# A change to a kernel

A Trainium2 kernel in raw Bass. Each change is traced through the code before it is run; then its result is given, and at the end why.

## The inputs

From the reference program:

~~~python
D_MODEL = 1024
BATCH = 1
SEQ = 256
DEPTH = 1
HEAD_DIM = 64
MIX_WIDTH = D_MODEL
RWKV_WIDTH = MIX_WIDTH // 2
MOBA_WIDTH = MIX_WIDTH - RWKV_WIDTH
RWKV_HEADS = RWKV_WIDTH // HEAD_DIM
MOBA_HEADS = MOBA_WIDTH // HEAD_DIM
DECAY_LORA = max(32, int(round(1.8 * D_MODEL ** 0.5 / 32)) * 32)
AAA_LORA = max(32, int(round(1.8 * D_MODEL ** 0.5 / 32)) * 32)
GATE_LORA = max(32, int(round(0.6 * D_MODEL ** 0.8 / 32)) * 32)
RWKV_LN_EPS = 64e-5
RWKV_PROJ = 3 * RWKV_WIDTH + DECAY_LORA + AAA_LORA + GATE_LORA
MOBA_PROJ = 3 * MOBA_WIDTH
IN_COLS = RWKV_PROJ + MOBA_PROJ
MOBA_BLOCK = 256
MOBA_TOPK = 3
MOBA_QUERY_CHUNK = 16
N_EXPERTS = 32
TOP_K = 4
D_FF = D_MODEL
SWIGLU_LIMIT = 7.0
SWIGLU_ALPHA = 1.702
EXPERT_ROWS = 128
NORM_EPS = 1e-6
N_MIXERS = 2
N_MEM = 256
MEM_HEADS = 4
MEM_HD = 64
SB_HEADS = 12
SB_HD = 64
SB_BLOCK = 128
HG_HEADS = 6
HG_DK = 128
HG_DV = 128
HG_CHUNK = 64
D_FF_2 = 4 * D_MODEL
D_MIX = SB_HEADS * SB_HD + MEM_HEADS * MEM_HD
LN_EPS = 1e-5
def setup_inputs(seed=0):
    out = dict(first_inputs(seed))
    for name, value in second_inputs(seed + 1).items():
        if name != "x":
            out[name + "_2"] = value
    return out
def setup_inputs(seed=0):
    import zlib
    import numpy as np
    out = dict(_drawn_inputs(seed))
    spreads = {}
    factors = {'norm1_g': 3.438,
     'rwkv_w_up': 8.0,
     'rwkv_k_k': 25.269,
     'rwkv_k_a': 3.539,
     'rwkv_ln_g': 18.589,
     'rwkv_ln_b': 45.591,
     'q_norm_g': 8.0,
     'k_norm_g': 8.0,
     'b_router': 30.878,
     'b_gate_up': 62.231,
     'b_down': 64.0,
     'ln_ffn_b_2': 2.782,
     'norm2_g': 4.894}
    for name, (base, spread) in spreads.items():
        noise = np.random.default_rng([zlib.crc32(name.encode()), seed]).standard_normal(out[name].shape)
        drawn = base * np.exp(spread * noise) if base else spread * noise
        out[name] = __import__('jax').numpy.asarray(drawn.astype(out[name].dtype))
    for name, factor in factors.items():
        out[name] = (out[name] * factor).astype(out[name].dtype)
    return out
~~~

## The kernel

This version passes the check below. Parts that the changes do not touch are left out, as marked.

~~~python
from contextlib import ExitStack
import math
import numpy as np
import concourse.bass as bass
from concourse import mybir
F32 = mybir.dt.float32
I32 = mybir.dt.int32
ALU = mybir.AluOpType
ACT = mybir.ActivationFunctionType
AX = mybir.AxisListType
P = 128
D = 1024
T = 256
KT = D // P
TT = T // P
HD = 64
RW = 512
RT = RW // P
# ... lines 19 to 27 left out
ALPHA = 2.0 ** 0.25
CAP = 64
RING = 8
PRO_RING = 4
# ... lines 32 to 39 left out
ROW = {}
_r = 0
for _name, _n in [("b_ada", 48), ("c", 8), ("norm1_g", 8), ("norm2_g", 8), ("mu", 15), ("w0", 4), ("a0", 4),
                  ("k_k", 4), ("k_a", 4), ("r_k", 4), ("ln_g", 4), ("ln_b", 4), ("qn", 1), ("kn", 1)]:
    ROW[_name] = _r
    _r += _n
N_ROWS = _r
ROW2 = {"lnm_g": N_ROWS, "lnm_b": N_ROWS + 8, "lnf_g": N_ROWS + 16, "lnf_b": N_ROWS + 24}
N_ROWS2 = 32
# ... lines 49 to 64 stand in the diff
}
class Chain:
    def __init__(self, eng, sem):
        self.eng, self.sem, self.n = eng, sem, 0
    def add(self, ins):
        self.n += 1
        ins.then_inc(self.sem, 1)
    def wait(self):
        self.eng.wait_ge(self.sem, self.n)
    def link(self, ins):
        self.add(ins)
        self.wait()
def build(nc, a, out):
    ctx = ExitStack()
    with ctx:
        def sb(name, shape, dt=F32):
            return ctx.enter_context(nc.sbuf_tensor(name, shape, dt))
        sems = {}
        def S(name):
            if name not in sems:
                sems[name] = ctx.enter_context(nc.semaphore(name))
            return sems[name]
        passed = {e: 0 for e in MILESTONES}
        def mark(name):
            e = next(e for e in MILESTONES if name in MILESTONES[e])
            assert MILESTONES[e][passed[e]] == name, (e, name)
            passed[e] += 1
            return S(f"{e}_milestones"), 1
        def at(name):
            e = next(e for e in MILESTONES if name in MILESTONES[e])
            return S(f"{e}_milestones"), MILESTONES[e].index(name) + 1
        ring = sb("ring", [P, RING, SLOT])
        ident = sb("ident", [P, P])
        ones = sb("ones", [P, P])
        blk = sb("blk", [P, P])
# ... lines 100 to 106 left out
        vmem = sb("vmem", [P, 2, T])
        sb_neg = sb("sb_neg", [P, 3 * P])
        mask_b = sb("mask_b", [P, 2 * P])
        mask_k = sb("mask_k", [P, 2 * P])
        lvl_c = sb("lvl_c", [P, 6, HD])
# ... lines 112 to 117 stand in the diff
        id4 = sb("id4", [P, E_N])
        mods = sb("mods", [P, 48])
        sc1 = sb("sc1", [P, KT])
        sc2 = sb("sc2", [P, KT])
        sigc = sb("sigc", [P, KT])
        rstd = sb("rstd", [P, T])
        small = sb("small", [P, 64])
# ... lines 125 to 145 left out
        yT = sb("yT", [P, KT, T])
        work = sb("work", [P, 6560])
        psum = ctx.enter_context(nc.psum_tensor("psum", [P, 8, 512], F32))
        def B(i):
            return psum[:, i, :]
        ws = ring[:, PRO_RING:RING, :].rearrange("p a b -> p (a b)")
        def view(base, off, shape):
            n = int(np.prod(shape))
            v = base[:, off:off + n]
            if len(shape) == 1:
                return v
            names = "abcd"[:len(shape)]
            kw = {names[i]: shape[i] for i in range(len(shape))}
            return v.rearrange(f"p ({' '.join(names)}) -> p {' '.join(names)}", **kw)
        hT_f = hT[:, :, :].rearrange("p a b -> p (a b)")
        tok_f = tok[:, :, :].rearrange("p a b -> p (a b)")
        work_f = work[:, :]
# ... lines 163 to 172 left out
        gT = view(ws, 11008, [RT, T])
        q_cum = view(ws, 12032, [RT, T])
        sg = view(ws, 13056, [RT, T])
        kk = view(ws, 14080, [RT, T])
        k2 = view(ws, 15104, [RT, T])
        praw = [view(work_f, 0, [4, T + 1]), view(work_f, 1028, [4, T + 1])]
        qk = view(work_f, 2056, [8, T])
        vm = view(work_f, 4104, [TT, RW])
        s0 = view(work_f, 5128, [RT, HD])
        bonus = view(work_f, 5384, [RT, T])
        lvl = view(ws, 3840, [len(LEVELS), P])
        lvl0n = view(ws, 4736, [P])
        bc16 = view(ws, 3840, [16, HD])
        sc_p = view(work_f, 0, [2, 3 * P])
        pt_p = view(work_f, 768, [2, 3 * P])
        ktr = [view(ws, 0, [8, 2 * P]), view(ws, 12032, [8, 2 * P])]
        atr = [view(ws, 2048, [8, P]), view(ws, 14080, [8, P])]
        y_inv = [view(ws, 3072, [8, HD]), view(work_f, 4096, [8, HD])]
        rr, uu = view(ws, 9984, [8, HD]), view(ws, 10496, [8, HD])
        diag = [view(work_f, 1024 * c, [8, HD]) for c in range(2)]
        off = [view(work_f, 1024 * c + 512, [8, HD]) for c in range(2)]
        bt = [view(work_f, 2048 + 512 * c, [8, HD]) for c in range(2)]
# ... lines 195 to 200 stand in the diff
        b_down = view(work_f, 0, [D])[0:E_N, :]
        silc_t = sb("silc_t", [P, KT, 32])
        silc = silc_t[:, :, :]
        ada_sb = [view(ws, 8192 + 512 * i, [512]) for i in range(2)]
        ada_late = [view(tok_f, 512 * i, [512]) for i in range(2)]
        act = view(work_f, 2048, [4, 2, CAP])
        act_tm = view(work_f, 2560, [512])
        xe = view(work_f, 3072, [4, 2, CAP])
        ended = yT[0:1, 2:8, :].rearrange("p a b -> p (a b)").rearrange("p (g e) -> p g e", g=N_ITEM)
        x_tm = yT[:, 0:2, :].rearrange("p a b -> p (a b)")
        ye = view(work_f, 3584, [512])
        sel = view(work_f, 4096, [TT, CAP])
        selw = view(work_f, 4224, [TT, 2, CAP])
        selT = view(work_f, 4480, [T])
        gt = view(work_f, 4736, [512])
        ut = view(work_f, 5248, [512])
        sgm = view(work_f, 5760, [512])
        one_e = view(work_f, 6272, [CAP])
        bgu = view(hT_f, 0, [512])
        mem_tok = view(ws, 9984, [TT, D])
# ... lines 221 to 235 left out
        def bank2(i):
            return B(i).rearrange("p (a b) -> p a b", a=2)
# ... lines 238 to 242 left out
        def pro_slot(n):
            return (n + 2) % PRO_RING
        def slot8(s, n=512):
            return ring[:, s, 0:KT * n].rearrange("p (k n) -> p k n", k=KT)
# ... lines 247 to 256 left out
        def _(sp_):
            def load(dst, src, sem):
                nc.sync.dma_start(dst, src).then_inc(sem, 16)
            for n in range(N_PRO):
                if n >= PRO_RING:
                    sp_.wait_ge(S("halves_used"), 2 * (n - PRO_RING + 1))
# ... lines 263 to 293 left out
            sp_.wait_ge(*at("y_ready"))
            for m in range(RING):
                if m >= PRO_RING:
                    sp_.wait_ge(S("halves_used"), 2 * (N_PRO - PRO_RING + (m - PRO_RING) + 1))
# ... lines 298 to 358 left out
        def _(g):
# ... lines 360 to 381 left out
            ch.wait()
# ... lines 383 to 407 left out
            ch.wait()
# ... lines 409 to 415 left out
            ch.wait()
# ... lines 417 to 440 left out
        def _(pe):
# ... lines 442 to 460 left out
            def arrived(n):
                pe.wait_ge(S(f"pro_in{pro_slot(n)}"), 16 * (sum(pro_slot(x) == pro_slot(n) for x in range(n + 1))))
            pe.wait_ge(*at("silc_ready"))
            for n in range(5):
                if n < 4:
# ... lines 466 to 469 left out
                    for k in range(KT):
                        q = 32 * (k % 4)
                        last = mm(B([0, 4][n % 2])[q:q + 32, :], silc[:, k, :], w[:, k, :], start=k < 4, stop=k >= 4)
                        if k % 4 == 3:
                            last.then_inc(S("halves_used"), 1)
                if n >= 1:
                    m = n - 1
                    pe.wait_ge(S("ada_copied"), m + 1)
                    if m >= 2:
                        pe.wait_ge(S("ada_summed"), m - 1)
# ... lines 480 to 488 left out
            def proj(n, job):
# ... lines 490 to 492 left out
                for half in range(2):
                    if job >= 4:
                        pe.wait_ge(S("proj_copied"), job - 3)
                    bank = 1 + job % 4
# ... lines 497 to 506 left out
                    last.then_inc(S("halves_used"), 1)
# ... lines 508 to 540 left out
            mm(B(0), blk[:, :], kki[:, 512:1024], start=True, stop=True).then_inc(*mark("kkss"))
            for n in (8, 9):
                if n == 8:
                    pe.wait_ge(*at("g_copied"))
# ... lines 545 to 564 left out
            pe.wait_ge(*at("rk_ready"))
            bon = bonus.rearrange("p m t -> p (m t)")
            mm(B(7), blk[:, :], bon[:, 0:512], start=True, stop=True)
            mm(B(0), blk[:, :], bon[:, 512:1024], start=True, stop=True).then_inc(*mark("bonss"))
# ... lines 569 to 572 left out
            vm_rows(0, range(4, KT)).then_inc(S("halves_used"), 1)
            pe.wait_ge(*at("qk_inv"))
            qk_spread(0, 5)
            qk_spread(2, 6)
            pe.wait_ge(*at("bonus_ready"))
# ... lines 578 to 583 left out
            vm_rows(1, range(4, KT)).then_inc(S("halves_used"), 1)
# ... lines 585 to 591 left out
            pe.wait_ge(*at("biki_ready"))
# ... lines 593 to 597 left out
            last.then_inc(*mark("biki_turned"))
            def mem_kv_part(i):
# ... lines 600 to 612 left out
                if i % 2:
                    last.then_inc(S("halves_used"), 1)
            def ada_product(x, bank):
                n = 8 + x if x < 10 else 10 + x
                arrived(n)
                for k in range(KT):
                    q = 32 * (k % 4)
                    last = mm(B(bank)[q:q + 32, :], silc[:, k, :], slot8(pro_slot(n))[:, k, :],
                              start=k < 4, stop=k >= 4)
                    if k % 4 == 3:
                        last.then_inc(S("halves_used"), 1)
            def ada_turn(x, bank):
                pe.wait_ge(S("ada_copied"), x + 1)
                for j in range(4):
                    last = tr(B(bank)[:, j * P:(j + 1) * P], ada_late[x % 2][:, j * P:(j + 1) * P])
                last.then_inc(S("ada_turned"), 1)
# ... lines 629 to 716 left out
            def wkv_out(c):
                o = B(4)
                for q, par_, m, p0 in heads:
                    h = 2 * m + par_
                    mm(o[p0:p0 + HD, m * P:(m + 1) * P], vtok[:, c, h * HD:(h + 1) * HD], ktr[c][:, q, P:2 * P],
                       start=m == 0, stop=False, skip_group_check=True)
                    if c:
                        mm(o[p0:p0 + HD, m * P:(m + 1) * P], s0[p0:p0 + HD, m, :], kr[p0:p0 + HD, m, 1, 1, :],
                           start=False, stop=False, skip_group_check=True)
                if c == 0:
                    for q, par_, m, p0 in heads:
# ... lines 728 to 733 stand in the diff
                else:
                    pe.wait_ge(S("s0_ready"), 1)
                for q, par_, m, p0 in heads:
                    h = 2 * m + par_
                    o = B(2 + par_)[:, m * HD:(m + 1) * HD]
                    last = mm(o, ktr[c][:, q, 0:P], vtok[:, c, h * HD:(h + 1) * HD], start=True, stop=c == 0)
                    if c:
                        last = mm(o, kr[p0:p0 + HD, m, 1, 0, :], s0[p0:p0 + HD, m, :], start=False, stop=True)
                last.then_inc(S("r_done"), 1)
# ... lines 743 to 751 stand in the diff
                    for a0 in (0, HD):
# ... lines 753 to 758 stand in the diff
                for q in range(8):
                    last = mm(B(1)[HD:P, q * HD:(q + 1) * HD], off[c][0:HD, q, :], uu[0:HD, q, :],
                              start=True, stop=True)
                last.then_inc(S("w_done"), 1)
# ... lines 763 to 768 left out
                if c == 0:
                    for q, par_, m, p0 in heads:
                        h = 2 * m + par_
                        last = mm(B(6)[p0:p0 + HD, m * HD:(m + 1) * HD], bitok[:, h * HD:(h + 1) * HD], uu[:, q, :],
                                  start=False, stop=m == RT - 1, skip_group_check=True)
                    last.then_inc(S("send_done"), 1)
                for q, par_, m, p0 in heads:
# ... lines 776 to 816 stand in the diff
            last.then_inc(*mark("x2ss"))
            ada_product(10, 3)
            ada_product(11, 2)
            ada_turn(10, 3)
            ada_turn(11, 2)
            pe.wait_ge(*at("h2_ready"))
# ... lines 823 to 828 left out
            last.then_inc(*mark("logits"))
            for b in range(4):
                for jj in range(2):
                    for i in range(TT):
                        k = 2 * b + jj
                        last = tr(B(4 + b)[:, (i * 2 + jj) * P:(i * 2 + jj + 1) * P], hT[:, k, i * P:(i + 1) * P])
                last.then_inc(S("h2_turned"), 1)
            pe.wait_ge(*at("sel_mask"))
            pe.wait_ge(S("ada_summed"), 12)
# ... lines 838 to 842 left out
            last.then_inc(*mark("ranks"))
# ... lines 844 to 846 left out
            last.then_inc(*mark("wt_turned"))
# ... lines 848 to 867 left out
            def scatter():
                for c in range(4):
                    for h in range(2):
                        m = 4 * h + c
                        last = mm(bank2(4 + m // 2)[:, m % 2, :], ye[CAP * h:CAP * (h + 1), c * P:(c + 1) * P],
                                  selT[CAP * h:CAP * (h + 1), :], start=False, stop=False,
                                  skip_group_check=True)
# ... lines 875 to 969 left out
            def sb_sums(i):
                pe.wait_ge(S("sb_sp"), i + 1)
                for par_ in range(2):
                    b = 2 + 2 * (i % 2) + par_
                    mm(B(b)[:, 0:3 * P], neg_tri[:, :], sp[i % 2][:, par_, 0:3 * P], start=False, stop=False,
                       skip_group_check=True)
                    last = mm(B(b)[:, P:T], neg_ones[:, :], sp[i % 2][:, par_, T:3 * P], start=False, stop=True,
                              skip_group_check=True)
# ... lines 978 to 1154 left out
        def _(ac):
# ... lines 1156 to 1190 left out
            for n, b in enumerate((4, 6)):
                ac.wait_ge(S("x_turned"), b - 3)
                A(xT[:, 2 * (b - 4):2 * (b - 4) + 2, :], bank2(b), ACT.Copy).then_inc(S("xcopy_a"), 1)
                A(hT[:, 2 * (b - 4):2 * (b - 4) + 2, :], bank2(b), ACT.Square).then_inc(S("xsq_a"), 1)
# ... lines 1195 to 1199 left out
            A(rstd[:, :], B(3)[:, 0:T], ACT.Sqrt, bias=small[:, 0:1], scale=1.0 / D).then_inc(S("rs_ready"), 1)
            for n in range(4):
                ac.wait_ge(S("halves_used"), 2 * n + 2)
                if n >= 2:
                    ac.wait_ge(S("ada_turned"), n - 1)
                A(ada_sb[n % 2], B([0, 4][n % 2]), ACT.Copy).then_inc(S("ada_copied"), 1)
# ... lines 1206 to 1211 left out
            def proj_copies(dsts):
                nonlocal job
                for dst in dsts:
                    ac.wait_ge(S("halves_used"), 2 * 4 + job + 1)
# ... lines 1216 to 1232 left out
            for m in range(RT):
                last = A(sg[:, m, :], bank2(5 + m // 2)[:, m % 2, :], ACT.Sigmoid,
                         bias=par[:, ROW["w0"] + m:ROW["w0"] + m + 1])
            last.then_inc(*mark("sg_ready"))
            ac.wait_ge(*at("lora_a"))
            for m in range(RT):
                last = A(aT[:, m, :], bank2([7, 0][m // 2])[:, m % 2, :], ACT.Sigmoid,
                         bias=par[:, ROW["a0"] + m:ROW["a0"] + m + 1])
# ... lines 1241 to 1245 left out
            A(kif, kk, ACT.Square).then_inc(*mark("kksq"))
# ... lines 1247 to 1249 left out
            last.then_inc(*mark("g_copied"))
# ... lines 1251 to 1254 left out
            for j in range(4):
                ac.wait_ge(S("halves_used"), 2 * 4 + job + 1)
                A(qk[:, 2 * j:2 * j + 2, :], bank2(1 + job % 4), ACT.Copy)
                A(yT[:, 2 * j:2 * j + 2, :], bank2(1 + job % 4), ACT.Square).then_inc(S("proj_copied"), 1)
                job += 1
            ac.wait_ge(*at("q_ready"))
            ac.wait_ge(*at("kk_ready"))
# ... lines 1262 to 1265 left out
            A(ki, q4, ACT.Exp, scale=EXP_HALF).then_inc(*mark("decays"))
            ac.wait_ge(*at("fac_arg"))
            A(fac[:, :], fac[:, :], ACT.Exp, scale=-EXP_HALF).then_inc(*mark("fac_ready"))
            ac.wait_ge(*at("qkss"))
            A(rstd[0:16, :], B(5)[0:16, 0:T], ACT.Sqrt, bias=small[0:16, 0:1], scale=1.0 / HD).then_inc(*mark("qk_rs"))
            nc.scalar.preload_act_table_set('natural_log_exp_and_others')
            ac.wait_ge(S("halves_used"), 2 * 10 + 1)
            A(vm[:, 0, :], B(1), ACT.Copy).then_inc(S("proj_copied"), 1)
            def rwkv_tokens():
                ac.wait_ge(S("halves_used"), 2 * 10 + 2)
                A(vm[:, 1, :], B(4), ACT.Copy).then_inc(S("proj_copied"), 1)
                ac.wait_ge(*at("vturned"))
                A(vtok[:, 0, :], B(5), ACT.Copy)
                A(vtok[:, 1, :], B(6), ACT.Copy).then_inc(*mark("vtok_ready"))
                ac.wait_ge(*at("biki_turned"))
                A(bitok, B(3), ACT.Copy, scale=-1.0)
                A(kitok, B(4), ACT.Copy).then_inc(*mark("biki_tok"))
            def ada_copy(x, bank):
                ac.wait_ge(S("halves_used"), 2 * (8 + x if x < 10 else 10 + x) + 2)
                if x >= 6:
                    ac.wait_ge(S("ada_turned"), x - 1)
                A(ada_late[x % 2], B(bank), ACT.Copy).then_inc(S("ada_copied"), 1)
            for i in range(RT):
# ... lines 1289 to 1299 left out
                A(pt_p[:, 0, :], B(3)[:, 0:3 * P], ACT.Copy)
                A(pt_p[:, 1, :], B(4)[:, 0:3 * P], ACT.Copy).then_inc(S("moba_tc"), 1)
                ac.wait_ge(S("moba_o"), i + 1)
                A(yT[:, 4 + i, :], B(5)[:, 0:T], ACT.Copy).then_inc(S("moba_oc"), 1)
                if i % 2:
                    ac.wait_ge(S("halves_used"), 2 * 11 + i // 2 + 1)
                    A((km, vmem)[i // 2][:, :, :], bank2(6), ACT.Copy).then_inc(S("mem_kv"), 1)
            def q8(v, n=8):
                return v.rearrange("p (q t) -> p q t", q=n)
            for c in range(TT):
                ac.wait_ge(S("kk_scores"), c + 1)
                for par_ in range(2):
                    last = A(diag[c][:, 4 * par_:4 * par_ + 4, :], q8(B([0, 6][c] + par_)[:, 0:T], 4), ACT.Copy)
                last.then_inc(S("kk_out"), 1)
                for par_ in range(2):
                    last = A(off[c][0:HD, 4 * par_:4 * par_ + 4, :], q8(B([0, 6][c] + par_)[0:HD, T:2 * T], 4), ACT.Copy)
                last.then_inc(S("kk_out"), 1)
            lv = [(4, 5, 6), (0, 1, 7)]
            for l in range(1, 6):
                for c in range(TT):
                    ac.wait_ge(S(f"bt_used{c}"), l)
# ... lines 1321 to 1352 stand in the diff
            ac.wait_ge(*at("x2ss"))
            A(rstd[:, :], B(0)[:, 0:T], ACT.Sqrt, bias=small[:, 0:1], scale=1.0 / D).then_inc(S("rs_ready"), 1)
            ada_copy(10, 3)
            ada_copy(11, 2)
            ac.wait_ge(S("xn_ready"), 2)
            for k in range(KT):
                last = A(hT[:, k, :], hT[:, k, :], ACT.Identity, bias=mods[:, 24 + k:25 + k], scale=sc2[:, k:k + 1])
            last.then_inc(*mark("h2_ready"))
# ... lines 1361 to 1363 left out
            for b in (0, 2):
                ac.wait_ge(S("h2_turned"), b + 1)
                A(tok[:, :, 2 * b * P:(2 * b + 2) * P], B(4 + b).rearrange("p (i x) -> p i x", i=2),
                  ACT.Copy).then_inc(S("h2tok_a"), 1)
            ac.wait_ge(*at("sel_mask"))
            for i in range(TT):
                last = A(prob[:, i, :], logit[:, i, :], ACT.Exp, bias=small[:, 40 + i:41 + i])
            last.then_inc(*mark("prob_e"))
            def x_out(g):
                ac.wait_ge(S("e_gather"), g)
                A(by_four(x_tm), B(0).rearrange("p (q c) -> p q c", c=4), ACT.Copy).then_inc(S("e_xtm"), 1)
            def xe_out(g):
                ac.wait_ge(S("e_xturn"), g)
                A(xe.rearrange("p c h s -> p (c h s)"), B(0), ACT.Copy).then_inc(S("e_xe"), 1)
# ... lines 1378 to 1383 left out
            with ac.Fori(0, total) as g:
                ac.wait_ge(S("e_gate"), g + 1)
                A(sgm, gt, ACT.Sigmoid, scale=1.702).then_inc(S("e_sig"), 1)
                x_out(g + 2)
                ac.wait_ge(S("e_actturn"), g + 1)
                A(act.rearrange("p c h s -> p (c h s)"), B(3), ACT.Copy).then_inc(S("e_actT"), 1)
                xe_out(g + 2)
                ac.wait_ge(S("e_down"), g * 2 + 2)
                A(ye, B(3), ACT.Copy).then_inc(S("e_ye"), 1)
# ... lines 1393 to 1398 left out
            def lin_a(j, dst, scale):
                ac.wait_ge(S("lin_done"), j + 1)
                A(dst, bank2(j % 2), ACT.Copy, scale=scale).then_inc(S("lin_a"), 1)
            def stay(i):
# ... lines 1403 to 1409 left out
                A(e, e, ACT.Ln, bias=1.0).then_inc(S("sb_ln"), 1)
            def weights(i):
                ac.wait_ge(S("sb_d"), i + 1)
                d = dd[i][:, :, 0:3 * P]
                A(d, d, ACT.Exp).then_inc(S("sb_w"), 1)
            def mem_exp(i):
                ac.wait_ge(S("mem_m"), i + 1)
                for r in range(4):
                    last = A(ms[:, r, :], B(6 + r // 2)[:, (r % 2) * T:(r % 2 + 1) * T], ACT.Exp,
                             bias=small[:, 16 + r:17 + r], accum_out=small[:, 20 + r:21 + r])
                last.then_inc(S("mem_e"), 1)
            def mem_turned_out(i):
                ac.wait_ge(S("mem_t"), i + 1)
                A(mpt.rearrange("p (a b) t -> p a (b t)", a=2), psum[:, 6:8, :], ACT.Copy).then_inc(S("mem_tc"), 1)
            def mem_values_out(i):
                ac.wait_ge(S("mem_o"), i + 1)
                A(yT[:, 6 + i, :], B(6)[:, 0:T], ACT.Copy).then_inc(S("mem_oc"), 1)
# ... lines 1427 to 1429 left out
            for b in range(2):
                ac.wait_ge(S("x3_turned"), b + 1)
                A(x3t[:, :, 2 * b * P:(2 * b + 2) * P], B(2 + b).rearrange("p (i x) -> p i x", i=2), ACT.Copy,
                  scale=ALPHA).then_inc(S("x3t_a"), 1)
# ... lines 1434 to 1453 left out
            for i in range(0, 6, 2):
                ac.wait_ge(S("sb_o"), i + 1)
                A(yT[:, i, :], B([0, 1, 6, 7, 2, 3][i])[:, 0:T], ACT.Copy).then_inc(S("sb_oc_a"), 1)
            def ln_root(n):
                ac.wait_ge(S("ln_stat"), n + 1)
                i = n % TT
                A(ln_r[:, i:i + 1], ln_mv[:, i, 1:2], ACT.Sqrt, bias=small[:, 2:3]).then_inc(S("ln_root"), 1)
            def x4_out(k, i):
                g0, b0 = ROW2["lnm_g"] + k, ROW2["lnm_b"] + k
                src = B(k // 4)[:, (k % 4) * P:(k % 4 + 1) * P] if i == 0 else B(2 + k // 2)[:, (k % 2) * P:(k % 2 + 1) * P]
                return A(xT[:, k, i * P:(i + 1) * P], src, ACT.Identity,
                         bias=par[:, b0:b0 + 1], scale=par[:, g0:g0 + 1])
# ... lines 1466 to 1474 left out
            for job in range(16):
# ... lines 1476 to 1478 left out
                A(fr[:, job % 2, :, :], bank2(job % 4), ACT.Relu).then_inc(S("up_relu"), 1)
# ... lines 1480 to 1482 left out
        def _(ve):
            ch = Chain(ve, S("dve_chain"))
            V = nc.vector
            def col(name, m, n=1):
                r = (ROW if name in ROW else ROW2)[name]
                return par[:, r + m:r + m + n]
# ... lines 1489 to 1491 left out
            V.memset(small[:, 3:64], 0.0).then_inc(*mark("eps_ready"))
            for n, b in enumerate((5, 7)):
                ve.wait_ge(S("x_turned"), b - 3)
                V.tensor_copy(xT[:, 2 * (b - 4):2 * (b - 4) + 2, :], bank2(b)).then_inc(S("xcopy_d"), 1)
# ... lines 1496 to 1507 left out
            def ada_sum(n, bank):
                ve.wait_ge(S("ada_turned"), n + 1)
                turned = B(bank).rearrange("p (j q r) -> p j q r", j=4, q=4)
                V.tensor_reduce(mods[:, 4 * n:4 * n + 4], turned[:, :, :, 0], AX.X, ALU.add).then_inc(S("ada_summed"), 1)
            for n in range(4):
                ada_sum(n, 5 + n % 2)
            ve.wait_ge(S("ada_summed"), 4)
# ... lines 1515 to 1522 left out
            for b in range(4):
                ve.wait_ge(S("mem_turned"), b + 1)
                V.tensor_copy(memT[:, 2 * b:2 * b + 2, :], bank2([7, 0, 2, 3][b])).then_inc(S("memT_ready"), 1)
            def mix_chunk(pr, dst, mu0, widths, copied):
# ... lines 1527 to 1536 left out
                ch.wait()
# ... lines 1538 to 1556 left out
            ch.wait()
# ... lines 1558 to 1560 left out
            V.tensor_tensor(sg, q_cum, sg, ALU.subtract).then_inc(*mark("q_ready"))
# ... lines 1562 to 1567 left out
            V.tensor_tensor(kk, kk, kif, ALU.mult).then_inc(*mark("kk_ready"))
# ... lines 1569 to 1572 left out
            ch.wait()
# ... lines 1574 to 1577 left out
            last.then_inc(*mark("rk_ready"))
            def c4(v):
                return v.rearrange("p m (c t) -> p m c t", c=TT)
            ve.wait_ge(*at("kk_ready"))
# ... lines 1582 to 1584 left out
            V.tensor_tensor(ki, ki, c4(k2), ALU.mult).then_inc(*mark("biki_ready"))
            ve.wait_ge(*at("qk_rs"))
            V.reciprocal(rstd[0:16, :], rstd[0:16, :]).then_inc(*mark("qk_inv"))
# ... lines 1588 to 1591 left out
            last.then_inc(*mark("bonus_ready"))
            V.tensor_tensor(kr[:, :, :, 0, :], kr[:, :, :, 0, :], c4(kk), ALU.mult)
            for n, (pair, bank) in enumerate([(0, 5), (2, 6), (1, 7), (3, 0)]):
                ve.wait_ge(S("qk_spread"), 2 * n + 2)
                V.scalar_tensor_tensor(out=qk[:, 2 * pair:2 * pair + 2, :], in0=bank2(bank),
                                       scalar=col("qn" if pair < 2 else "kn", 0), in1=qk[:, 2 * pair:2 * pair + 2, :],
                                       op0=ALU.mult, op1=ALU.mult).then_inc(S("qk_ready"), 1)
            V.tensor_tensor(kr[:, :, :, 1, :], kr[:, :, :, 1, :], c4(r_m), ALU.mult)
            for i in range(RT):
# ... lines 1601 to 1608 left out
                ch.wait()
                ch.add(V.tensor_reduce(small[:, 24:26], sc_p[:, :, 0:P], AX.X, ALU.max))
                ch.add(V.tensor_reduce(small[:, 26:28], sc_p[:, :, P:3 * P], AX.X, ALU.max))
                ch.wait()
                V.tensor_scalar(small[:, 16:20], small[:, 24:28], -ATT_SCALE, None, ALU.mult).then_inc(S("moba_m"), 1)
                ve.wait_ge(S("moba_e"), i + 1)
                ch.link(V.reciprocal(small[:, 28:32], small[:, 20:24]))
                V.tensor_tensor(sc_p[:, :, 0:P], sc_p[:, :, 0:P],
                                small[:, 28:30].unsqueeze(2).broadcast_to([P, 2, P]), ALU.mult)
# ... lines 1618 to 1623 stand in the diff
                return v.rearrange("p (q t) -> p q t", q=n)
            lv = [(4, 5, 6), (0, 1, 7)]
            for c in range(TT):
                x_bank = [4, 0][c]
                ve.wait_ge(S("kk_out"), 2 * c + 1)
                ch.add(V.tensor_tensor(xt_inv[c], diag[c], b8(lvl_c[:, 0, :]), ALU.mult))
                ve.wait_ge(S("x_scores"), c + 1)
                for j in range(2):
                    ch.add(V.tensor_tensor(x_inv[c][:, 4 * j:4 * j + 4, :], q8(B(x_bank + j)[:, 0:T], 4),
                                           lvl0n_c[:, :].unsqueeze(1).broadcast_to([P, 4, HD]), ALU.mult))
                ch.wait()
# ... lines 1635 to 1637 left out
                for j in range(2):
                    last = V.tensor_tensor(atr[c][:, 4 * j:4 * j + 4, :], q8(B(2 + j), 4),
                                           mask_b[:, P:2 * P].unsqueeze(1).broadcast_to([P, 4, P]), ALU.mult)
                last.then_inc(S("atr_ready"), 1)
            for l in range(1, 6):
                for c in range(TT):
                    ve.wait_ge(S(f"xtp{c}"), l)
                    if l < 5:
                        ve.wait_ge(S(f"xp{c}"), l)
                        V.tensor_tensor(x_inv[c], x_inv[c], q8(B(lv[c][2])), ALU.subtract).then_inc(S(f"x_ready{c}"), 1)
                    V.tensor_tensor(xt_inv[c], xt_inv[c], q8(B(lv[c][1])), ALU.subtract).then_inc(S(f"xt_ready{c}"), 1)
                    if l < 5 and c == 0:
                        ve.wait_ge(S("k_scores"), l)
                        kc, kh = (l - 1) // 2, (l - 1) % 2
                        for j in range(2):
                            q0 = 4 * j + 2 * kh
                            last = V.tensor_tensor(ktr[kc][:, q0:q0 + 2, :], q8(B(2 + j), 2),
                                                   mask_k[:, :].unsqueeze(1).broadcast_to([P, 2, T]), ALU.mult)
                        last.then_inc(S("ktr_ready"), 1)
# ... lines 1657 to 1663 stand in the diff
                if c == 0:
                    ve.wait_ge(S("send_done"), 1)
# ... lines 1666 to 1689 stand in the diff
                                           op0=ALU.add, op1=ALU.mult))
            for b in range(4):
                ve.wait_ge(S("halves_used"), 2 * 18 + b + 1)
                for jj in range(2):
                    k = 2 * b + jj
                    last = V.scalar_tensor_tensor(out=xT[:, k, :], in0=bank2(4 + b)[:, jj, :],
# ... lines 1696 to 1699 left out
            ch.link(V.reciprocal(rstd[:, :], rstd[:, :]))
            ve.wait_ge(*at("x2_ready"))
            V.tensor_tensor(hT[:, :, :], xT[:, :, :], rb, ALU.mult).then_inc(S("xn_ready"), 1)
            ada_sum(10, 3)
            ada_sum(11, 2)
            ve.wait_ge(S("ada_summed"), 12)
            ch.link(V.tensor_tensor(mods[:, 40:48], mods[:, 40:48], par[:, 40:48], ALU.add))
            ve.wait_ge(*at("logits"))
# ... lines 1708 to 1710 left out
            ch.wait()
# ... lines 1712 to 1715 left out
            ch.wait()
# ... lines 1717 to 1719 left out
            ch.wait()
# ... lines 1721 to 1723 left out
            ch.wait()
# ... lines 1725 to 1730 left out
            ve.wait_ge(*at("prob_e"))
# ... lines 1732 to 1737 left out
            ve.wait_ge(*at("ranks"))
# ... lines 1739 to 1744 left out
            ch.wait()
# ... lines 1746 to 1756 left out
            ve.wait_ge(*at("wt_turned"))
# ... lines 1758 to 1811 left out
            def lin_d(j, dst, scale=1.0):
                ve.wait_ge(S("lin_done"), j + 1)
                src = B(j % 2) if len(dst.shape) == 2 else bank2(j % 2)
                V.tensor_scalar(dst, src, scale, None, ALU.mult).then_inc(S("lin_d"), 1)
# ... lines 1816 to 1832 left out
            def mem_max(i):
# ... lines 1834 to 1836 left out
                V.tensor_scalar(small[:, 16:20], small[:, 24:28], -1.0, None, ALU.mult).then_inc(S("mem_m"), 1)
# ... lines 1838 to 1868 left out
            for i in range(1, 6, 2):
                ve.wait_ge(S("sb_o"), i + 1)
                V.tensor_copy(yT[:, i, :], B([0, 1, 6, 7, 2, 3][i])[:, 0:T]).then_inc(S("sb_oc_d"), 1)
            def half(v, h):
# ... lines 1873 to 1886 left out
            for i in range(TT):
# ... lines 1888 to 1891 left out
                for h in range(2):
                    V.tensor_scalar(half(tok[:, i, :], h), half(tok[:, i, :], h), ln_mv[:, i, 0:1], ln_r[:, i:i + 1],
                                    ALU.subtract, ALU.mult).then_inc(S("ln_xn"), 1)
            for k in (2, 3, 6, 7):
                ve.wait_ge(S("ln_turned"), 2 + k // 2)
                V.tensor_scalar(xT[:, k, P:T], B(2 + k // 2)[:, (k % 2) * P:(k % 2 + 1) * P], col("lnm_g", k),
                                col("lnm_b", k), ALU.mult, ALU.add).then_inc(S("x4_d"), 1)
# ... lines 1899 to 1903 left out
            ch.wait()
# ... lines 1905 to 1911 left out
            ch.wait()
# ... lines 1913 to 1940 left out
~~~

## The check

Each version is built for the chip and then run in the instruction-level simulator with its race detector on. The run must end, and the outputs must be finite and agree with the reference within bounds. A version can fail by a data race, a semaphore race, a deadlock, NaN or inf, wrong values, a read of memory that it has not written, or a refusal by the build. The simulator fills memory that was never written with NaN and refuses most reads of bytes that still belong to an earlier tile.

## Change 1, to the kernel above

~~~diff
--- before.py
+++ after.py
@@ -49,16 +49,16 @@
 MILESTONES = {
     "tensor": [
         "par_turned", "xss", "lora_w", "lora_a", "lora_g", "kkss", "bonss", "qkss", "vturned",
-        "biki_turned", "gn_mean", "gn_var", "x2ss", "logits", "ranks", "wt_turned",
+        "biki_turned", "x2ss", "logits", "ranks", "wt_turned",
     ],
     "scalar": [
         "sigc_ready", "h_ready", "tanh_ready", "gate_sig", "sg_ready", "a_ready", "kksq",
         "g_copied", "kk_norm", "decays", "fac_ready", "qk_rs", "vtok_ready", "biki_tok",
-        "gn_meanc", "gn_sq", "gn_rs", "x2sq", "h2_ready", "prob_e",
+        "x2sq", "h2_ready", "prob_e",
     ],
     "vector": [
         "eps_ready", "xsq_d", "silc_ready", "mods_ready", "kk_raw", "q_ready", "fac_arg",
-        "kk_ready", "rk_ready", "biki_ready", "qk_inv", "bonus_ready", "gn_cent", "y_ready",
+        "kk_ready", "rk_ready", "biki_ready", "qk_inv", "bonus_ready", "cen_ready", "y_ready",
         "x2_ready", "sel_mask", "wt_ready", "npass_ready", "zeroed",
         "wtT_ready",
     ],
@@ -112,6 +112,7 @@
         lvl0n_c = sb("lvl0n_c", [P, HD])
         id_c = sb("id_c", [P, HD])
         strip = sb("strip", [P, 30])
+        cen = sb("cen", [P, P])
         par = sb("par", [P, N_ROWS + N_ROWS2])
         b_rout = sb("b_rout", [1, E_N])
         w_rout = sb("w_rout", [P, KT, E_N])
@@ -195,6 +196,8 @@
         x_inv = [view(work_f, 3072, [8, HD]), view(ws, 15104, [8, HD])]
         xt_inv = [view(work_f, 3584, [8, HD]), view(ws, 15616, [8, HD])]
         w2 = view(work_f, 4608, [8, HD])
+        gn_sq = [view(ws, 6912 + 1024 * c, [RT, P]) for c in range(2)]
+        gn_y = [view(ws, 7424 + 1024 * c, [RT, P]) for c in range(2)]
         prow = view(ws, 0, [P])
         prow2 = view(ws, 128, [P])
         wl = view(work_f, 2056, [3, RW])
@@ -728,6 +731,17 @@
                         h = 2 * m + par_
                         mm(B(6)[p0:p0 + HD, m * HD:(m + 1) * HD], kitok[:, h * HD:(h + 1) * HD],
                            vtok[:, 0, h * HD:(h + 1) * HD], start=m == 0, stop=False, skip_group_check=True)
+            def group_centre(c, bank):
+                pe.wait_ge(S("yo_copied"), c + 1)
+                if c == 0:
+                    pe.wait_ge(*at("cen_ready"))
+                mm(B(bank), cen[:, :], yT[:, 0:RT, c * P:(c + 1) * P], start=True, stop=True)\
+                    .then_inc(S("gn_centred"), 1)
+            def group_spread(c, bank):
+                pe.wait_ge(S("gn_squared"), c + 1)
+                pe.wait_ge(S("gn_scaled"), c + 1)
+                mm(B(bank), blk[:, :], gn_sq[c].rearrange("p m t -> p (m t)"), start=True, stop=True)\
+                    .then_inc(S("gn_spread"), 1)
             for c in range(TT):
                 if c == 0:
                     pe.wait_ge(S("ktr_ready"), 4)
@@ -743,9 +757,10 @@
                 if c == 0:
                     for c_ in range(TT):
                         pe.wait_ge(S(f"xt_ready{c_}"), 6)
+                else:
+                    group_centre(0, 6)
+                    pe.wait_ge(S("ada_summed"), 5)
                 ada_product(4 + c, 7)
-                if c:
-                    pe.wait_ge(S("yo_copied"), 1)
                 pe.wait_ge(S("rr_a"), c + 1)
                 pe.wait_ge(S("rr_d"), c + 1)
                 for q in range(8):
@@ -753,6 +768,8 @@
                         last = mm(B(0)[a0:a0 + HD, q * HD:(q + 1) * HD], xt_inv[c][a0:a0 + HD, q, :],
                                   rr[a0:a0 + HD, q, :], start=True, stop=True)
                 last.then_inc(S("w_done"), 1)
+                if c:
+                    group_spread(0, 6)
                 wkv_out(c)
                 ada_turn(4 + c, 7)
                 pe.wait_ge(S("w_copied"), 2 * c + 1)
@@ -776,41 +793,35 @@
                     last = mm(B(4)[p0:p0 + HD, m * P:(m + 1) * P], uu[:, q, :], atr[c][:, q, :],
                               start=False, stop=m == RT - 1, skip_group_check=True)
                 last.then_inc(S("yo_done"), 1)
-            yrf = yT[:, 0:RT, :].rearrange("p m t -> p (m t)")
-            pe.wait_ge(S("yo_copied"), 2)
-            for j in range(2):
-                last = mm(B(j), blk[:, :], yrf[:, 512 * j:512 * (j + 1)], start=True, stop=True)
-            last.then_inc(*mark("gn_mean"))
+            def w_out_part(n, half, ks):
+                for jj in range(2):
+                    j = 2 * half + jj
+                    for k in ks:
+                        last = mm(bank2(4 + 2 * (n - 18) + half)[:, jj, :], slot8(pro_slot(n))[:, k, j * P:(j + 1) * P],
+                                  yT[:, k, :], start=k == 4 and jj == 0, stop=k == 3, skip_group_check=True)
+                return last
+            group_centre(1, 0)
             pe.wait_ge(S("ada_summed"), 6)
             ada_product(6, 7)
-            ada_product(7, 6)
-            pe.wait_ge(*at("gn_sq"))
-            gsq = work_f[:, 0:1024]
-            for j in range(2):
-                last = mm(B(2 + j), blk[:, :], gsq[:, 512 * j:512 * (j + 1)], start=True, stop=True)
-            last.then_inc(*mark("gn_var"))
+            group_spread(1, 0)
+            ada_product(7, 2)
             ada_turn(6, 7)
-            ada_turn(7, 6)
-            pe.wait_ge(S("ada_summed"), 7)
-            ada_product(8, 7)
-            pe.wait_ge(S("ada_summed"), 8)
-            ada_product(9, 6)
-            ada_turn(8, 7)
-            ada_turn(9, 6)
+            ada_turn(7, 2)
+            ada_product(8, 1)
+            ada_product(9, 3)
+            ada_turn(8, 1)
+            ada_turn(9, 3)
+            arrived(18)
+            w_out_part(18, 0, range(4, KT))
             pe.wait_ge(*at("y_ready"))
-            for n in (18, 19):
-                arrived(n)
-                if n == 19:
+            w_out_part(18, 0, range(4)).then_inc(S("halves_used"), 1)
+            for half in range(1, 4):
+                n = 18 + half // 2
+                if half == 2:
+                    arrived(19)
                     pe.wait_ge(S("ada_summed"), 10)
-                w = slot8(pro_slot(n))
-                for half in range(2):
-                    b = 4 + 2 * (n - 18) + half
-                    for jj in range(2):
-                        j = 2 * half + jj
-                        for k in range(KT):
-                            last = mm(bank2(b)[:, jj, :], w[:, k, j * P:(j + 1) * P], yT[:, k, :],
-                                      start=k == 0, stop=k == KT - 1)
-                    last.then_inc(S("halves_used"), 1)
+                w_out_part(n, half % 2, range(4, KT))
+                w_out_part(n, half % 2, range(4)).then_inc(S("halves_used"), 1)
             pe.wait_ge(*at("x2sq"))
             for k in range(KT):
                 last = mm(B(0)[:, 0:T], ones[:, :], hT[:, k, :], start=k == 0, stop=k == KT - 1)
@@ -1321,32 +1332,33 @@
                     if l > 1:
                         ac.wait_ge(S(f"xp{c}"), l - 1)
                     A(y_inv[c], q8(B(lv[c][0])), ACT.Copy).then_inc(S(f"y_copied{c}"), 1)
+            def group_square(c, bank):
+                ac.wait_ge(S("gn_centred"), c + 1)
+                A(gn_sq[c], q8(B(bank), RT), ACT.Square).then_inc(S("gn_squared"), 1)
+            def group_root(c, bank):
+                ac.wait_ge(S("gn_spread"), c + 1)
+                ch.link(A(gn_sq[c], q8(B(bank), RT), ACT.Ln, bias=small[:, 1:2], scale=1.0 / HD))
+                A(gn_sq[c], gn_sq[c], ACT.Exp, scale=-0.5).then_inc(S("gn_root"), 1)
             for c in range(TT):
                 ac.wait_ge(S("r_done"), c + 1)
                 A(rr[:, 0:4, :], q8(B(2)[:, 0:T], 4), ACT.Copy).then_inc(S("rr_a"), 1)
+                if c:
+                    group_square(0, 6)
                 ada_copy(4 + c, 7)
                 ac.wait_ge(S("w_done"), 3 * c + 1)
                 A(uu, q8(B(0)), ACT.Copy).then_inc(S("w_copied"), 1)
+                if c:
+                    group_root(0, 6)
                 ac.wait_ge(S("w_done"), 3 * c + 2)
                 A(w2[HD:P, :, :], q8(B(1)[HD:P, :]), ACT.Copy).then_inc(S("w_copied"), 1)
                 ac.wait_ge(S("yo_done"), c + 1)
                 A(yT[:, 0:RT, c * P:(c + 1) * P], q8(B(4), RT), ACT.Copy).then_inc(S("yo_copied"), 1)
-            gsq = view(work_f, 0, [RT, T])
-            gmean = view(work_f, 1024, [RT, T])
-            ac.wait_ge(*at("gn_mean"))
-            for j in range(2):
-                last = A(gmean[:, 2 * j:2 * j + 2, :], bank2(j), ACT.Copy, scale=1.0 / HD)
-            last.then_inc(*mark("gn_meanc"))
-            ac.wait_ge(*at("gn_cent"))
-            A(gsq, yT[:, 0:RT, :], ACT.Square).then_inc(*mark("gn_sq"))
+            group_square(1, 0)
             ada_copy(6, 7)
-            ada_copy(7, 6)
-            ac.wait_ge(*at("gn_var"))
-            for j in range(2):
-                last = A(gmean[:, 2 * j:2 * j + 2, :], bank2(2 + j), ACT.Sqrt, bias=small[:, 1:2], scale=1.0 / HD)
-            last.then_inc(*mark("gn_rs"))
-            ada_copy(8, 7)
-            ada_copy(9, 6)
+            group_root(1, 0)
+            ada_copy(7, 2)
+            ada_copy(8, 1)
+            ada_copy(9, 3)
             ac.wait_ge(*at("x2_ready"))
             dma(b_down, a["b_down"][0], S("b_down_in"))
             A(hT[:, :, :], xT[:, :, :], ACT.Square).then_inc(*mark("x2sq"))
@@ -1618,6 +1630,15 @@
                 V.tensor_tensor(sc_p[:, :, P:3 * P], sc_p[:, :, P:3 * P],
                                 small[:, 30:32].unsqueeze(2).broadcast_to([P, 2, T]), ALU.mult)\
                     .then_inc(S("moba_p"), 1)
+            def group_scale(c, bank):
+                ve.wait_ge(S("gn_centred"), c + 1)
+                V.tensor_tensor(gn_y[c], q8(B(bank), RT), gT[:, :, c * P:(c + 1) * P], ALU.mult)\
+                    .then_inc(S("gn_scaled"), 1)
+            def group_out(c):
+                ve.wait_ge(S("gn_root"), c + 1)
+                ve.wait_ge(S("gn_scaled"), c + 1)
+                ch.link(V.tensor_tensor(gn_y[c], gn_y[c], gn_sq[c], ALU.mult))
+                return V.tensor_tensor(yT[:, 0:RT, c * P:(c + 1) * P], gn_y[c], bonus[:, :, c * P:(c + 1) * P], ALU.add)
             def b8(v):
                 return v.unsqueeze(1).broadcast_to([P, 8, HD])
             def q8(v, n=8):
@@ -1657,7 +1678,20 @@
             for c in range(TT):
                 ve.wait_ge(S("r_done"), c + 1)
                 V.tensor_copy(rr[:, 4:8, :], q8(B(3)[:, 0:T], 4)).then_inc(S("rr_d"), 1)
+                if c:
+                    group_scale(0, 6)
                 ada_sum(4 + c, 7)
+                if c == 0:
+                    ve.wait_ge(*at("g_copied"))
+                    ve.wait_ge(*at("bonus_ready"))
+                    for m in range(RT):
+                        ch.add(V.scalar_tensor_tensor(out=bonus[:, m, :], in0=bonus[:, m, :], scalar=col("ln_b", m),
+                                                      in1=gT[:, m, :], op0=ALU.add, op1=ALU.mult))
+                    ch.wait()
+                    for m in range(RT):
+                        ch.add(V.tensor_scalar(gT[:, m, :], gT[:, m, :], col("ln_g", m), None, ALU.mult))
+                    V.scalar_tensor_tensor(out=cen[:, :], in0=blk[:, :], scalar=-1.0 / HD, in1=ident[:, :],
+                                           op0=ALU.mult, op1=ALU.add).then_inc(*mark("cen_ready"))
                 ve.wait_ge(S("w_done"), 3 * c + 3)
                 V.tensor_tensor(uu[HD:P, :, :], uu[HD:P, :, :], q8(B(5)[HD:P, :]), ALU.subtract)\
                     .then_inc(S("u_ready"), 1)
@@ -1666,24 +1700,13 @@
                     ve.wait_ge(*at("fac_ready"))
                     V.tensor_tensor(s0[:, :, :], q8(B(6)[:, 0:T], RT), fac[:, :].unsqueeze(2).broadcast_to([P, RT, HD]),
                                     ALU.mult).then_inc(S("s0_ready"), 1)
-            yr = yT[:, 0:RT, :]
-            gmean = view(work_f, 1024, [RT, T])
-            ve.wait_ge(*at("gn_meanc"))
-            V.tensor_tensor(yr, yr, gmean, ALU.subtract).then_inc(*mark("gn_cent"))
+            ch.add(group_out(0))
+            group_scale(1, 0)
             ada_sum(6, 7)
-            ada_sum(7, 6)
-            ve.wait_ge(*at("gn_rs"))
-            ch.link(V.reciprocal(gmean, gmean))
-            ve.wait_ge(*at("gn_cent"))
-            ch.link(V.tensor_tensor(yr, yr, gmean, ALU.mult))
-            for m in range(RT):
-                ch.add(V.tensor_scalar(yT[:, m, :], yT[:, m, :], col("ln_g", m), col("ln_b", m), ALU.mult, ALU.add))
-            ch.wait()
-            ch.link(V.tensor_tensor(yr, yr, bonus, ALU.add))
-            V.tensor_tensor(yr, yr, gT, ALU.mult).then_inc(*mark("y_ready"))
-            ve.wait_ge(*at("y_ready"))
-            ada_sum(8, 7)
-            ada_sum(9, 6)
+            group_out(1).then_inc(*mark("y_ready"))
+            ada_sum(7, 2)
+            ada_sum(8, 1)
+            ada_sum(9, 3)
             ve.wait_ge(S("ada_summed"), 10)
             ch.link(V.tensor_tensor(mods[:, 16:40], mods[:, 16:40], par[:, 16:40], ALU.add))
             ch.link(V.scalar_tensor_tensor(out=sc2[:, :], in0=mods[:, 32:40], scalar=1.0, in1=col("norm2_g", 0, 8),
~~~

### Trace

1. The diff, hunk by hunk.
 - MILESTONES: drops `gn_mean`, `gn_var`, `gn_meanc`, `gn_sq`, `gn_rs`, `gn_cent`; adds `cen_ready` between `bonus_ready` and `y_ready`.
 - New SBUF tensor `cen` [P, P], 512 B per partition.
 - Views `gn_sq` at ws 6912 and 7936, `gn_y` at ws 7424 and 8448, 512 words each.
 - PE: `group_centre`, `group_spread`; semaphores `gn_centred`, `gn_spread`; bank 6 for c=0, bank 0 for c=1.
 - PE chunk loop and tail: `yo_copied` wait moved, `ada_summed` 5 added, ada banks now 7, 2, 1, 3, output projection split by k.
 - ACT: `group_square`, `group_root` (Ln, Exp) replace mean copy, Square and Sqrt.
 - DVE: `group_scale`, `group_out`, in-place `bonus` and `gT`, `cen`; old normalisation removed.

2. Milestones. DVE marks `bonus_ready`, then `cen_ready` at c=0, then `y_ready`, in list order. Every removed mark loses both its increment and its waits: PE `gn_sq`, ACT `gn_mean`/`gn_cent`/`gn_var`, DVE `gn_meanc`/`gn_rs`/`gn_cent`. The assert in `mark` closes it.

3. Algebra. `cen` = ident − blk/64, symmetric, so the matmul yields y minus the group mean. The spread sums squares; Ln with scale 1/64 and `small[:, 1:2]`, then Exp of −0.5, gives the inverse root. `bonus` becomes (bonus + ln_b)·g and `gT` becomes g·ln_g; the old result (x·ln_g + ln_b + bonus)·g expands to the same sum. `ch.wait()` separates the read of `gT` from its overwrite. Ln and Exp are both in the preloaded `natural_log_exp_and_others` set.

4. Views. `gT` is ws 11008–12032, `uu` ends at 11008, `rr` starts at 9984, `atr[0]` ends at 3072, `ktr[1]` starts at 12032. No printed live view covers 6912–8960; `ada_sb` (8192–9216) belongs to the first four ada products. Some ws views are left out, so nothing more can be said of that range. The ring refill of ws waits for `y_ready`, after the last read of `gn_y[1]`.

5. Bank 6 before `group_centre(0, 6)`. DVE reads B(6) for `s0` at c=0. Can PE overwrite it early? At c=1 PE first runs `pe.wait_ge(S("s0_ready"), 1)`, incremented by that read. Closed. `yo_copied` 1 comes from ACT at the end of c=0 and `cen_ready` from DVE in c=0, so neither wait blocks for ever.

6. The c=1 trip. PE: `r_done` 2, centre into B(6), `gn_centred` 1, `ada_summed` 5, ada 5, `w_done` 4, spread. ACT: `rr_a` 2, square, ada copy 5, `uu`, root. DVE: `rr_d` 2, scale, ada sum 5. The spread waits for `gn_squared` 1 and `gn_scaled` 1, both issued before anything that needs the spread. No cycle. `gn_centred` follows `cen_ready`, so the `gT` products have finished when `group_scale` reads them.

7. What orders the two readers of bank 6? ACT has `ac.wait_ge(S("gn_centred"), c + 1)` then Square from `q8(B(bank), RT)`. DVE has `ve.wait_ge(S("gn_centred"), c + 1)` then `V.tensor_tensor(gn_y[c], q8(B(bank), RT), gT...)`. Both take all 128 partitions and all 512 columns of one bank, both woken by the same increment. `gn_squared` and `gn_scaled` are awaited only by PE before the read (DVE waits `gn_scaled` later), so neither reader waits for the other.

8. Is a pair of reads harmless? The Trainium skill's page on PSUM says ScalarE and VectorE may not access the same bank and quadrant at the same time, two reads included; it raises `PSUM_COLLISION` and reads come back wrong. With c=0 the bank is 6 in every quadrant. Each read streams 512 elements per lane, roughly half a microsecond. ACT first issues its `rr` copy and DVE its own, both finishing before PE's centred product would normally land (PE awaits neither), so start times are close. The suspicion stays open as a bank conflict.

9. Does the printed passing code share a bank this way? `rr` is split B(2) for ACT, B(3) for DVE; x copies are split 4, 6 against 5, 7; `x4_out` and the DVE copies for k in (2, 3, 6, 7) fall on different banks; `qk` and its Square both run on ACT. No printed pair reads one bank from two engines unordered. The new pair is therefore a new kind of access.

10. Second chunk. `group_centre(1, 0)` writes B(0) after `yo_copied` 2, which follows ACT's `uu` copy from B(0). Then `group_square(1, 0)` and `group_scale(1, 0)` both wait for `gn_centred` 2: the same unordered pair on bank 0. DVE may arrive later because `group_out(0)` comes first, but that is timing, not order.

11. Ada tail. Product 6 in bank 7 waits for `ada_summed` 6. Bank 2 was read by ACT before `rr_a` 2, bank 1 by ACT before `w_copied` 4, bank 3 by DVE before `rr_d` 2; all awaited by PE. `ada_late[x % 2]` is guarded by `ada_turned` x−1: x=8 needs 7, given by turn 6, which PE issues before. Closed without a cycle.

12. Output projection. Bank 4: jj=0, k=4 starts and clears the bank's bits; jj=1 finds them clear and overwrites; k=0..3 add later. The page on PSUM supports this for one start per bank with disjoint columns. Banks 5 and 6 are written after `y_ready`, bank 7 after `ada_summed` 10. `halves_used` still rises once per half, matching DVE's `2 * 18 + b + 1`. yT[4..7] is written by ACT before `yo_copied` 2.

13. Remaining operands. `cen` matmul has a [P, 4, 128] moving operand against a 512-column output, equal element counts; the `mm` helper is left out. The definition of `ch` in the scalar function is left out as well. Growth is 512 B and the total cannot be formed.

14. Weighing. Values, slots, waits and the accumulation order close. One thing does not: ACT Square and DVE multiply read PSUM bank 6, then bank 0, with the same wait and no order between them. The forecast is a PSUM bank conflict, first met at chunk 0's centred product; the doubt is whether two reads are flagged.

Verdict before the run: it fails with a data race (chance of passing: 42 in 100).

### Result

The version failed with a data race.

~~~text
PsumBankConflict: PSUM bank conflict (core 0): Activation READ(psum) and the earlier DVE READ(psum) both use PSUM bank 6, partitions 0-31, and nothing orders them: the earlier instruction is DVE instruction #170 and engine Activation is only synchronized with DVE instructions through #168.
Prior Instruction I-4470 : DVE TensorTensor wait:S[gn_centred]>=1 out=[dt.float32@ring_set+23808:[[32768, 128], [1, 512]]] in=[dt.float32@psum_set+3072:[[4096, 128], [1, 512]], dt.float32@ring_set+27392:[[32768, 128], [256, 4], [1, 128]]] op=AluOpType.mult  update:S[gn_scaled]++1
Current Instruction I-3907 : ACT Activation wait:S[gn_centred]>=1 out=[dt.float32@ring_set+23296:[[32768, 128], [1, 512]]] in=[dt.float32@psum_set+3072:[[4096, 128], [1, 512]], 0, 1, 0] func=ActivationFunctionType.Square  update:S[gn_squared]++1
~~~

## Trying a fix

Step 7 found this fault, and step 10 its repeat on bank 0. DVE #170, I-4470, and Activation's I-3907 both wait only for `gn_centred` 1; Activation is ordered through #168. `group_scale` must wait for the square, which needs nothing from DVE.

~~~diff
--- before.py
+++ after.py
@@ -1633,4 +1633,5 @@
             def group_scale(c, bank):
                 ve.wait_ge(S("gn_centred"), c + 1)
+                ve.wait_ge(S("gn_squared"), c + 1)
                 V.tensor_tensor(gn_y[c], q8(B(bank), RT), gT[:, :, c * P:(c + 1) * P], ALU.mult)\
                     .then_inc(S("gn_scaled"), 1)
~~~

Both calls of `group_scale` now start after the Square of their chunk has finished, so banks 6 and 0 are read in turn. No cycle forms: each Square needs `gn_centred` and earlier Activation work only, and the spread already waits for both readers. No space is added. The remaining risk is a second fault hidden behind the first, chiefly a left-out view over ws 6912 to 8960; the later bank uses recount as ordered, so a pass is likely. Chance of passing: 83 in 100.

The patched version passed the check.

The patched version passed, so the added wait cures the fault in both chunks; it was not run on a chip. It gives up only the overlap of the two reads, and makes the `gn_centred` wait of `group_scale` redundant. "which needs nothing from DVE" is too strong: `group_centre(0, 6)` waits for `cen_ready`, a DVE mark. The square needs nothing that DVE issues after its own new wait. The forecast's worry about `ws` rested on left-out lines.

## Why change 1 failed

The deciding rule is in the message ("both use PSUM bank 6 ... and nothing orders them") and on the Trainium skill's PSUM page, which counts read against read as a collision.

Before the change only ACT read the group sums from PSUM. It copied the mean into `gmean` in SBUF, and DVE subtracted it from there after `gn_meanc`.

A chip would be harmed when the reads overlap: the PSUM page reports `PSUM_COLLISION`, status 1004 and wrong data for a ScalarE read beside a VectorE read. Whether these two overlap in time on a chip was not run.

The trace in hindsight. The forecast was right. Step 7 decided it by finding that "neither reader waits for the other", and step 8 supplied the read-against-read rule. The result settles step 14's doubt "whether two reads are flagged": they are. Step 8's closeness of start times is a timing guess that the finding does not need. Step 10's second pair, on bank 0 for c = 1, is real in the printed code but was not reached by the failing run; the patched version lacks it, since its `group_scale` waits for `gn_squared` in both chunks. Steps 4 and 13 lean on left-out lines: some `ws` views, the `mm` helper and the scalar `ch`. The pass of the patched version showed no fault there.

To carry over. When a change gives ScalarE and VectorE each a read of the same PSUM bank in the same 32-partition quadrant, check that the waits order one reader after the other, because read against read collides too.
